# A change to a kernel

A Trainium2 kernel in Tile for eight cores. Each change is traced through the code before it is run; then its result is given, and at the end why.

## The inputs

From the reference program:

~~~python
D_MODEL = 1024
BATCH = 1
SEQ = 512
DEPTH = 1
N_GROUPS_A = 8
GROUP_DIM_A = 64
WIDTH_A = N_GROUPS_A * GROUP_DIM_A
CHUNK = 128
N_HEADS_B = 8
HEAD_DIM_B = 64
WIDTH_B = N_HEADS_B * HEAD_DIM_B
MOBA_BLOCK = 256
MOBA_TOPK = 3
Q_BLOCK = 64
ROPE_THETA = 10000.0
D_FF = 2816
CONV_WIDTH = 3
DEEPNORM_ALPHA = (2.0 * DEPTH) ** 0.25
DEEPNORM_BETA = (8.0 * DEPTH) ** -0.25
LN_EPS = 1e-5
PROJ_WIDTH = 2 * WIDTH_A + 3 * WIDTH_B + 2 * D_MODEL
kernel_name = "hybrid_sgu_moba_convffn_deepnorm"
_first_inputs = setup_float32
_narrow_inputs = setup_float32
~~~

The reference program's inputs, by name, type and shape, before any split over the cores:

~~~text
x: bfloat16 [1, 512, 1024]
w_in: bfloat16 [1, 1024, 4608]
b_gate: bfloat16 [1, 2048]
sgu_ln_g: bfloat16 [1, 512]
sgu_ln_b: bfloat16 [1, 512]
w_spatial: bfloat16 [1, 8, 128, 128]
b_spatial: bfloat16 [1, 8, 128]
w_branch_a: bfloat16 [1, 512, 1024]
w_branch_b: bfloat16 [1, 512, 1024]
w_out: bfloat16 [1, 1024, 1024]
ln1_g: bfloat16 [1, 1024]
ln1_b: bfloat16 [1, 1024]
w_up: bfloat16 [1, 1024, 5632]
conv_w: bfloat16 [1, 3, 5632]
conv_b: bfloat16 [1, 5632]
w_down: bfloat16 [1, 2816, 1024]
ln2_g: bfloat16 [1, 1024]
ln2_b: bfloat16 [1, 1024]
~~~

## The kernel

This version passes the check below. Lines that stand in the diff are not repeated here, as marked.

~~~python
import numpy as np
import ml_dtypes
from concourse import mybir
import concourse.bass as bass
ALU = mybir.AluOpType
ACTF = mybir.ActivationFunctionType
AX = mybir.AxisListType
BF = mybir.dt.bfloat16
F32 = mybir.dt.float32
G8 = [list(range(8))]
CORES = ("core_a", "core_b", "hbm")
# ... lines 12 to 182 stand in the diff
            nc.vector.bn_aggr(out=mv[:, t, :], in_=stv[:, :, t, :])
        ve = T([128, 4], F32, "ve")
# ... lines 185 to 201 stand in the diff
        vn = T([128, 4, 64], BF, "vn")
        for t in range(4):
            nc.vector.tensor_scalar(out=vn[:, t, :], in0=vu[:, t, 0:64], scalar1=mv[:, t, 0:1], scalar2=rs[:, t:t + 1],
                                    op0=ALU.subtract, op1=ALU.mult)
        nc.vector.tensor_mul(out=vn[:], in0=vn[:], in1=gs[:].unsqueeze(1).to_broadcast([128, 4, 64]))
# ... lines 207 to 275 stand in the diff
            ps_p = PS([128, 2], F32, "ps_p" + nm)
            nc.tensor.matmul(ps_p[:], lhsT=pair[:], rhs=s2[:], start=True, stop=True)
            mu = T([128, 2], F32, "mu" + nm)
# ... lines 279 to 321 stand in the diff
            nc.vector.tensor_mul(out=hd[:].rearrange("p r t -> p (r t)"), in0=ga[0:m, :], in1=cc[1][0:m, :])
# ... lines 323 to 339 stand in the diff
~~~

## The check

Each version is built for the chip and then run in the instruction-level simulator with its race detector on. The run must end, and the outputs must be finite and agree with the reference within bounds. A version can fail by a data race, a semaphore race, a deadlock, NaN or inf, wrong values, a read of memory that it has not written, or a refusal by the build. The simulator fills memory that was never written with NaN and refuses most reads of bytes that still belong to an earlier tile. Tile gives a tile its slot at its first write; tiles of one tag take their slots in the order in which the code first writes them, while other ready work may be reordered; a deadlock over slots is found when the kernel is built. The race detector takes semaphore waits and drains, with what follows from them, as order. Queue order serves between TensorE's matmuls and transposes, except in the row-tile case below; on another engine it does not order a compute instruction's write after an earlier compute instruction's read, whatever the distance. It also counts as data races, when nothing orders them, two engines on one PSUM bank and 32-partition quadrant, reads included; two matmuls from different row tiles of one tiling mode into one bank and quadrant; and two Pool instructions in which different Q7 cores both read or both write the same 16 partitions, the cores being counted from each operand's start partition. A wait on an engine's compute instruction covers its earlier compute instructions. Most reads of SBUF or PSUM bytes last written under another tensor's name are refused, padding included.

## Change 1, to the kernel above

~~~diff
--- before.py
+++ after.py
@@ -12,171 +12,224 @@
 ALPHA = 2.0 ** 0.25
 EPS = 1e-5
 NEG = -1e30
+DEPTH_Q = 4
 def input_shard_spec():
     return {
-        "x": (None, CORES, None),
         "sgu_ln_g": (None, CORES),
         "sgu_ln_b": (None, CORES),
         "w_spatial": (None, CORES, None, None),
         "b_spatial": (None, CORES, None),
+        "b_gate": (None, CORES),
     }
 def _consts():
     half = 32
     inv = 10000.0 ** (-np.arange(half, dtype=np.float64) / half)
-    ang = np.arange(512, dtype=np.float64)[:, None] * inv[None, :]
-    d = np.arange(64)
-    cos = np.cos(ang)[:, d % 32].T
-    sin = np.sin(ang)[:, d % 32].T
-    cos = np.concatenate([cos, cos], 0)
-    sin = np.concatenate([sin, sin], 0)
+    ang = (np.arange(512, dtype=np.float64)[:, None] * inv[None, :]).reshape(4, 128, 32).transpose(1, 0, 2)
+    cos, sin = np.cos(ang), np.sin(ang)
     ident = np.eye(128)
     p = np.arange(128)
     maskq = np.where(p[None, :] > p[:, None], NEG, 0.0)
     maskt = maskq.T
     tril_t = (p[:, None] <= p[None, :]).astype(np.float64)
-    perm = np.zeros((128, 128))
-    for blk in (0, 64):
-        for i in range(32):
-            perm[blk + 32 + i, blk + i] = -1.0
-            perm[blk + i, blk + 32 + i] = 1.0
     pair = 0.5 * ((p[:, None] % 64) == (p[None, :] % 64))
-    c1 = np.concatenate([ident, perm, cos, sin], 1)
+    c1 = np.concatenate([ident, cos.reshape(128, 128), sin.reshape(128, 128)], 1)
     c2 = np.concatenate([maskq, maskt, tril_t, pair], 1)
-    return c1.astype(ml_dtypes.bfloat16), c2.astype(ml_dtypes.bfloat16)
+    ind = np.zeros((8, 4, 128))
+    for v in range(4):
+        for h in range(2):
+            ind[2 * v + h, v, h * 64:(h + 1) * 64] = 1.0
+    return [a.astype(ml_dtypes.bfloat16) for a in (c1, c2, ind.reshape(8, 512))]
 def kernel(tc, ins, outs):
     nc = tc.nc
     out = outs[0]
-    c1_np, c2_np = _consts()
+    c1_np, c2_np, ind_np = _consts()
     c1_d = nc.inline_tensor(c1_np, name="const_one")
     c2_d = nc.inline_tensor(c2_np, name="const_two")
-    pid = nc.sync.partition_id()
-    with tc.sbuf_pool(name="sb", bufs=1) as sb, tc.psum_pool(name="ps", bufs=8) as pp:
+    ind_d = nc.inline_tensor(ind_np, name="const_ind")
+    with tc.sbuf_pool(name="sb", bufs=1) as sb, tc.psum_pool(name="ps", bufs=1) as pp:
         def T(shape, dt, name):
             return sb.tile(shape, dt, name=name)
-        def PS(shape, dt, name):
-            return pp.tile(shape, dt, name=name, tag="ps")
-        xs = T([64, 1024], BF, "xs")
-        nc.sync.dma_start(out=xs[:], in_=ins["x"][0])
-        c1 = T([128, 1280], BF, "c1")
+        def PS(shape, dt, name, tag="mm"):
+            return pp.tile(shape, dt, name=name, tag=tag, bufs={"mm": 4, "tr": 2, "acc": 2}[tag])
+        xb = T([128, 4, 1024], BF, "xb")
+        xin = ins["x"][0].rearrange("(t p) n -> p t n", p=128)
+        nc.sync.dma_start(out=xb[:, 0, :], in_=xin[:, 0, :])
+        c1 = T([128, 384], BF, "c1")
         nc.scalar.dma_start(out=c1[:], in_=c1_d[:])
-        ident, perm = c1[:, 0:128], c1[:, 128:256]
-        cos, sin = c1[:, 256:768], c1[:, 768:1280]
+        ident = c1[:, 0:128]
+        cosv = c1[:, 128:256].rearrange("p (t f) -> p t f", t=4)
+        sinv = c1[:, 256:384].rearrange("p (t f) -> p t f", t=4)
+        pid = nc.sync.partition_id()
         win = ins["w_in"][0].rearrange("(k p) n -> p k n", p=128)
+        w_va = T([128, 8, 128], BF, "w_va")
+        nc.sync.dma_start(out=w_va[:, :, 0:64], in_=win[:, :, bass.ds(pid * 64 + 512, 64)])
+        nc.sync.dma_start(out=w_va[:, :, 64:128], in_=win[:, :, bass.ds(pid * 64, 64)])
+        for t in range(1, 4):
+            nc.sync.dma_start(out=xb[:, t, :], in_=xin[:, t, :])
         w_qk = T([128, 8, 128], BF, "w_qk")
         nc.sync.dma_start(out=w_qk[:, :, 0:64], in_=win[:, :, bass.ds(pid * 64 + 1024, 64)])
         nc.sync.dma_start(out=w_qk[:, :, 64:128], in_=win[:, :, bass.ds(pid * 64 + 1536, 64)])
-        w_uv = T([128, 8, 192], BF, "w_uv")
-        nc.sync.dma_start(out=w_uv[:, :, 0:64], in_=win[:, :, bass.ds(pid * 64 + 512, 64)])
-        nc.sync.dma_start(out=w_uv[:, :, 64:128], in_=win[:, :, bass.ds(pid * 64, 64)])
-        nc.sync.dma_start(out=w_uv[:, :, 128:192], in_=win[:, :, bass.ds(pid * 64 + 2048, 64)])
-        w_g = T([128, 8, 2, 128], BF, "w_g")
-        nc.sync.dma_start(out=w_g[:, :, 0, :], in_=win[:, :, bass.ds(pid * 128 + 2560, 128)])
-        nc.sync.dma_start(out=w_g[:, :, 1, :], in_=win[:, :, bass.ds(pid * 128 + 3584, 128)])
+        w_v = T([128, 8, 64], BF, "w_v")
+        nc.sync.dma_start(out=w_v[:], in_=win[:, :, bass.ds(pid * 64 + 2048, 64)])
+        fifo = []
+        def bulk(o, i):
+            d = nc.sync.dma_start(out=o, in_=i)
+            if len(fifo) >= DEPTH_Q:
+                tc.add_manual_dep(d.ins, fifo[-DEPTH_Q].ins.name,
+                                  mybir.DependencyInfo(mybir.DependencyClass.Sync, mybir.DependencyReason.DATA),
+                                  reason="queue depth")
+            fifo.append(d)
         c2 = T([128, 512], BF, "c2")
-        nc.scalar.dma_start(out=c2[:], in_=c2_d[:])
+        bulk(c2[:], c2_d[:])
         maskq, maskt, trilt, pair_b = (c2[:, i * 128:(i + 1) * 128] for i in range(4))
         wsp = T([128, 128], BF, "wsp")
-        nc.gpsimd.dma_start(out=wsp[:], in_=ins["w_spatial"][0, 0])
+        nc.scalar.dma_start(out=wsp[:], in_=ins["w_spatial"][0, 0])
+        gs = T([128, 64], BF, "gs")
+        nc.scalar.dma_start(out=gs[:], in_=ins["sgu_ln_g"][0:1, :].to_broadcast([128, 64]))
+        bs_ = T([128, 64], BF, "bs_")
+        nc.scalar.dma_start(out=bs_[:], in_=ins["sgu_ln_b"][0:1, :].to_broadcast([128, 64]))
         rows = T([16, 352], BF, "rows")
         nc.vector.memset(rows[:], 0.0)
-        gs = T([128, 64], BF, "gs")
-        nc.gpsimd.dma_start(out=gs[:], in_=ins["sgu_ln_g"][0:1, :].to_broadcast([128, 64]))
-        bs_ = T([128, 64], BF, "bs_")
-        nc.gpsimd.dma_start(out=bs_[:], in_=ins["sgu_ln_b"][0:1, :].to_broadcast([128, 64]))
-        nc.sync.dma_start(out=rows[8:9, 0:128], in_=ins["b_gate"][0:1, bass.ds(pid * 128, 128)])
-        nc.sync.dma_start(out=rows[9:10, 0:128], in_=ins["b_gate"][0:1, bass.ds(pid * 128 + 1024, 128)])
-        nc.gpsimd.dma_start(out=rows[10:11, 0:128], in_=ins["b_spatial"][0])
-        nc.sync.dma_start(out=rows[0:3, :], in_=ins["conv_w"][0, :, bass.ds(pid * 352, 352)])
-        nc.sync.dma_start(out=rows[3:6, :], in_=ins["conv_w"][0, :, bass.ds(pid * 352 + 2816, 352)])
-        nc.sync.dma_start(out=rows[6:7, :], in_=ins["conv_b"][0:1, bass.ds(pid * 352, 352)])
-        nc.sync.dma_start(out=rows[7:8, :], in_=ins["conv_b"][0:1, bass.ds(pid * 352 + 2816, 352)])
+        nc.scalar.dma_start(out=rows[8:10, 0:128], in_=ins["b_gate"][0].rearrange("(g n) -> g n", g=2))
+        nc.scalar.dma_start(out=rows[10:11, 0:128], in_=ins["b_spatial"][0])
+        w_g = T([128, 8, 256], BF, "w_g")
+        for k in range(0, 8, 4):
+            bulk(w_g[:, k:k + 4, :], win[:, k:k + 4, bass.ds(pid * 256 + 2560, 256)])
+        w_a = T([128, 4, 1024], BF, "w_a")
+        wav = ins["w_branch_a"][0].rearrange("(k p) n -> p k n", p=128)
+        w_b = T([128, 4, 1024], BF, "w_b")
+        wbv = ins["w_branch_b"][0].rearrange("(k p) n -> p k n", p=128)
+        for k in range(4):
+            bulk(w_a[:, k, :], wav[:, k, :])
+        for k in range(4):
+            bulk(w_b[:, k, :], wbv[:, k, :])
         xr = T([128, 512], BF, "xr")
         for h in range(2):
-            nc.gpsimd.dma_start(out=xr[h * 64:(h + 1) * 64, :], in_=ins["x"][0, :, h * 512:(h + 1) * 512])
-        lnp = {}
-        for nm in ("ln1_g", "ln1_b", "ln2_g", "ln2_b"):
-            t = T([128, 512], BF, nm)
-            for h in range(2):
-                nc.gpsimd.dma_start(out=t[h * 64:(h + 1) * 64, :], in_=ins[nm][0:1, h * 512:(h + 1) * 512].to_broadcast([64, 512]))
-            lnp[nm] = t
-        w_a = T([128, 4, 1024], BF, "w_a")
-        nc.sync.dma_start(out=w_a[:], in_=ins["w_branch_a"][0].rearrange("(k p) n -> p k n", p=128))
-        w_b = T([128, 4, 1024], BF, "w_b")
-        nc.sync.dma_start(out=w_b[:], in_=ins["w_branch_b"][0].rearrange("(k p) n -> p k n", p=128))
+            bulk(xr[h * 64:(h + 1) * 64, :], ins["x"][0, bass.ds(pid * 64, 64), h * 512:(h + 1) * 512])
         w_o = T([128, 8, 1024], BF, "w_o")
-        nc.sync.dma_start(out=w_o[:], in_=ins["w_out"][0].rearrange("(k p) n -> p k n", p=128))
+        wov = ins["w_out"][0].rearrange("(k p) n -> p k n", p=128)
+        for k in range(8):
+            bulk(w_o[:, k, :], wov[:, k, :])
+        for i, (o, nm) in enumerate(((0, "conv_w"), (3, "conv_w"), (6, "conv_b"), (7, "conv_b"))):
+            off = 0 if i in (0, 2) else 2816
+            src = ins["conv_w"][0] if i < 2 else ins["conv_b"]
+            n = 3 if i < 2 else 1
+            nc.sync.dma_start(out=rows[o:o + n, :], in_=src[0:n, bass.ds(pid * 352 + off, 352)])
+        ind = T([8, 512], BF, "ind")
+        nc.scalar.dma_start(out=ind[:], in_=ind_d[:])
+        lnr = T([8, 512], BF, "lnr")
+        for v, nm in enumerate(("ln1_g", "ln1_b", "ln2_g", "ln2_b")):
+            nc.scalar.dma_start(out=lnr[2 * v:2 * v + 2, :], in_=ins[nm][0].rearrange("(h n) -> h n", h=2))
         w_up = T([128, 8, 704], BF, "w_up")
         wupr = ins["w_up"][0].rearrange("(k p) n -> p k n", p=128)
-        nc.sync.dma_start(out=w_up[:, :, 0:352], in_=wupr[:, :, bass.ds(pid * 352, 352)])
-        nc.sync.dma_start(out=w_up[:, :, 352:704], in_=wupr[:, :, bass.ds(pid * 352 + 2816, 352)])
+        for k in range(0, 8, 4):
+            for g in range(2):
+                bulk(w_up[:, k:k + 4, g * 352:(g + 1) * 352], wupr[:, k:k + 4, bass.ds(pid * 352 + 2816 * g, 352)])
         wdr = ins["w_down"][0].rearrange("(r f) n -> f r n", r=8)
         CH = [(0, 128), (128, 128), (256, 96)]
         w_d = []
         for c, (o, m) in enumerate(CH):
             t = T([m, 8, 1024], BF, f"w_d{c}")
-            for r0 in range(0, 8, 2):
-                nc.sync.dma_start(out=t[:, r0:r0 + 2, :], in_=wdr[o:o + m, r0:r0 + 2, :])
+            for r0 in range(8):
+                bulk(t[:, r0:r0 + 1, :], wdr[o:o + m, r0:r0 + 1, :])
             w_d.append(t)
+        V = T([128, 4, 65], BF, "V")
+        nc.gpsimd.memset(V[:, :, 64:65], 1.0)
+        nhalf = T([128, 4], F32, "nhalf")
+        nc.gpsimd.memset(nhalf[:], -0.5)
+        qkT = T([128, 2, 512], BF, "qkT")
+        nc.gpsimd.memset(qkT[64:128, :, :], 0.0)
         ones = T([128, 128], BF, "ones")
         nc.gpsimd.memset(ones[:], 1.0)
-        nhalf = T([128, 4], F32, "nhalf")
-        nc.gpsimd.memset(nhalf[:], -0.5)
-        qT = T([128, 512], BF, "qT")
-        kT = T([128, 512], BF, "kT")
-        nc.gpsimd.memset(qT[64:128, :], 0.0)
-        nc.gpsimd.memset(kT[64:128, :], 0.0)
-        V = T([128, 4, 65], BF, "V")
-        nc.gpsimd.memset(V[:, :, 64:65], 1.0)
         def bcast(name, o, i, kind, pat):
             with tc.collective(replica_groups=G8, shared_outs=[o], sems=1, stream=name) as cc:
                 (recv,) = cc.sems
                 inc = cc.remote_dma_broadcast_einops(o, i, remote_sem=recv, **{kind: pat})
                 cc.wait_inc(recv, inc, acquire=[o])
-        ps_x = PS([128, 8, 64], BF, "ps_x")
-        for k in range(8):
-            nc.tensor.transpose(ps_x[:, k, :], xs[:, k * 128:(k + 1) * 128], ident[0:64, 0:64])
-        xsT = T([128, 512], BF, "xsT")
-        nc.vector.tensor_copy(out=xsT[:], in_=ps_x[:].rearrange("p k t -> p (k t)"))
-        xT = T([128, 8, 8, 64], BF, "xT")
-        bcast("agx", xT[:], xsT[:].rearrange("p (k t) -> p k t", k=8), "repeat", "R p k t -> S p k R t")
-        xTv = xT[:].rearrange("p k r t -> p k (r t)")
-        ps_qk = PS([128, 512], F32, "ps_qk")
-        for k in range(8):
-            nc.tensor.matmul(ps_qk[:], lhsT=w_qk[:, k, :], rhs=xTv[:, k, :], start=k == 0, stop=k == 7)
-        qk = T([128, 512], BF, "qk")
-        nc.scalar.copy(out=qk[:], in_=ps_qk[:])
-        ps_rot = PS([128, 512], F32, "ps_rot")
-        nc.tensor.matmul(ps_rot[:], lhsT=perm, rhs=qk[:], start=True, stop=True)
-        qc = T([128, 512], BF, "qc")
-        nc.vector.tensor_mul(out=qc[:], in0=qk[:], in1=cos)
-        qs = T([128, 512], BF, "qs")
-        nc.vector.tensor_mul(out=qs[:], in0=ps_rot[:], in1=sin)
-        nc.vector.tensor_add(out=kT[0:64, :], in0=qc[64:128, :], in1=qs[64:128, :])
-        nc.vector.tensor_add(out=qT[0:64, :], in0=qc[0:64, :], in1=qs[0:64, :])
+        xT = T([128, 8, 512], BF, "xT")
         vu = T([128, 4, 128], BF, "vu")
-        for t2 in range(2):
-            ps_uv = PS([128, 2, 256], F32, f"ps_uv{t2}")
-            for t in range(2):
-                tt = t2 * 2 + t
-                for k in range(8):
-                    nc.tensor.matmul(ps_uv[:, t, 0:192], lhsT=xTv[:, k, tt * 128:tt * 128 + 128], rhs=w_uv[:, k, :],
-                                     start=(k == 0), stop=(k == 7))
-            nc.vector.tensor_copy(out=V[:, 2 * t2:2 * t2 + 2, 0:64], in_=ps_uv[:, :, 128:192])
-            nc.scalar.activation(out=vu[:, 2 * t2:2 * t2 + 2, :], in_=ps_uv[:, :, 0:128], func=ACTF.Gelu)
-        cw = []
-        for c, (o, m) in enumerate(CH):
-            ps_c = PS([128, 16], BF, f"ps_c{c}")
-            nc.tensor.transpose(ps_c[0:m, :], rows[:, o:o + m], ident[0:16, 0:16])
-            t = T([128, 16], F32, f"cw{c}")
-            nc.vector.tensor_copy(out=t[0:m, :], in_=ps_c[0:m, :])
-            cw.append(t)
-        bgh = T([128, 2], F32, "bgh")
-        nc.vector.tensor_scalar(out=bgh[:], in0=cw[0][:, 8:10], scalar1=0.5, scalar2=None, op0=ALU.mult)
         st = T([128, 4, 6], F32, "st")
         for t in range(4):
+            tok = slice(t * 128, t * 128 + 128)
+            for kh in range(2):
+                ps_x = PS([128, 4, 128], BF, f"ps_x{t}{kh}", "tr")
+                for k in range(4):
+                    kk = kh * 4 + k
+                    nc.tensor.transpose(ps_x[:, k, :], xb[:, t, kk * 128:(kk + 1) * 128], ident)
+                if kh == 0:
+                    nc.vector.tensor_copy(out=xT[:, kh * 4:kh * 4 + 4, tok], in_=ps_x[:])
+                else:
+                    nc.scalar.copy(out=xT[:, kh * 4:kh * 4 + 4, tok], in_=ps_x[:])
+            ps_vu = PS([128, 128], F32, f"ps_vu{t}")
+            for k in range(8):
+                nc.tensor.matmul(ps_vu[:], lhsT=xT[:, k, tok], rhs=w_va[:, k, :], start=k == 0, stop=k == 7)
+            nc.scalar.activation(out=vu[:, t, :], in_=ps_vu[:], func=ACTF.Gelu)
             nc.vector.bn_stats(out=st[:, t, :], in_=vu[:, t, 0:64])
         st_all = T([128, 8, 24], F32, "st_all")
         bcast("agst", st_all[:], st[:].rearrange("p a b -> p (a b)"), "repeat", "R p f -> S p R f")
+        qkr = T([128, 4, 2, 64], BF, "qkr")
+        for t2 in range(2):
+            tt = slice(t2 * 2, t2 * 2 + 2)
+            ps_qk = PS([128, 2, 128], F32, f"ps_qk{t2}")
+            for t in range(2):
+                tok = slice((t2 * 2 + t) * 128, (t2 * 2 + t) * 128 + 128)
+                for k in range(8):
+                    nc.tensor.matmul(ps_qk[:, t, :], lhsT=xT[:, k, tok], rhs=w_qk[:, k, :], start=k == 0, stop=k == 7)
+            qv = ps_qk[:].rearrange("p t (a f) -> p t a f", f=32)
+            rc = T([128, 2, 4, 32], BF, f"rc{t2}")
+            rsn = T([128, 2, 4, 32], BF, f"rsn{t2}")
+            nc.vector.tensor_mul(out=rc[:], in0=qv, in1=cosv[:, tt, :].unsqueeze(2).to_broadcast([128, 2, 4, 32]))
+            nc.vector.tensor_mul(out=rsn[:], in0=qv, in1=sinv[:, tt, :].unsqueeze(2).to_broadcast([128, 2, 4, 32]))
+            rc5 = rc[:].rearrange("p t (q h) f -> p (t q) h f", h=2)
+            rs5 = rsn[:].rearrange("p t (q h) f -> p (t q) h f", h=2)
+            o5 = qkr[:, tt, :, :].rearrange("p t q (h f) -> p (t q) h f", h=2)
+            nc.vector.tensor_sub(out=o5[:, :, 0, :], in0=rc5[:, :, 0, :], in1=rs5[:, :, 1, :])
+            nc.vector.tensor_add(out=o5[:, :, 1, :], in0=rc5[:, :, 1, :], in1=rs5[:, :, 0, :])
+            ps_q = PS([64, 2, 256], BF, f"ps_q{t2}", "tr")
+            for q in range(2):
+                for t in range(2):
+                    nc.tensor.transpose(ps_q[:, q, t * 128:t * 128 + 128], qkr[:, t2 * 2 + t, q, :], ident)
+            nc.scalar.copy(out=qkT[0:64, :, t2 * 256:t2 * 256 + 256], in_=ps_q[:])
+        qT, kT = qkT[:, 0, :], qkT[:, 1, :]
+        negm = T([128, 4], F32, "negm")
+        dg = T([128, 4, 128], BF, "dg")
+        def scores(i):
+            n = 128 * (i + 1)
+            ps_s = PS([128, 512], F32, f"ps_s{i}")
+            nc.tensor.matmul(ps_s[:, 0:n], lhsT=qT[:, i * 128:i * 128 + 128], rhs=kT[:, 0:n], start=True, stop=False, skip_group_check=True)
+            nc.tensor.matmul(ps_s[:, n - 128:n], lhsT=ident, rhs=maskq, start=False, stop=True, skip_group_check=True)
+            nc.vector.tensor_reduce(out=negm[:, i:i + 1], in_=ps_s[:, 0:n], axis=AX.X, op=ALU.max, negate=True)
+            nc.vector.tensor_scalar(out=dg[:, i, :], in0=ident, scalar1=negm[:, i:i + 1], scalar2=None, op0=ALU.mult)
+        order = (3, 2, 1, 0)
+        for i in order:
+            scores(i)
+        ps_v = PS([128, 4, 64], F32, "ps_v")
+        for t in range(4):
+            for k in range(8):
+                nc.tensor.matmul(ps_v[:, t, :], lhsT=xT[:, k, t * 128:t * 128 + 128], rhs=w_v[:, k, :], start=k == 0, stop=k == 7)
+        nc.scalar.copy(out=V[:, :, 0:64], in_=ps_v[:])
+        ps_y = PS([128, 4, 65], F32, "ps_y", "acc")
+        for i in order:
+            ps_t = PS([128, 4, 128], F32, f"ps_t{i}")
+            for j in range(i + 1):
+                nc.tensor.matmul(ps_t[:, j, :], lhsT=kT[:, j * 128:j * 128 + 128], rhs=qT[:, i * 128:i * 128 + 128],
+                                 start=j == 0, stop=False, skip_group_check=True)
+            nc.tensor.matmul(ps_t[:, i, :], lhsT=ident, rhs=maskt, start=False, stop=False, skip_group_check=True)
+            for j in range(i + 1):
+                nc.tensor.matmul(ps_t[:, j, :], lhsT=ones[:], rhs=dg[:, i, :], start=False, stop=j == i, skip_group_check=True)
+            pt = T([128, i + 1, 128], BF, f"pt{i}")
+            nc.scalar.activation(out=pt[:], in_=ps_t[:, 0:i + 1, :], func=ACTF.Exp, scale=0.125)
+            for j in range(i + 1):
+                nc.tensor.matmul(ps_y[:, i, :], lhsT=pt[:, j, :], rhs=V[:, j, :],
+                                 start=(j == 0 and i == order[0]), stop=(j == i), skip_group_check=True)
+        rinv = T([128, 4, 1], F32, "rinv")
+        nc.vector.reciprocal(out=rinv[:], in_=ps_y[:, :, 64:65])
+        yb = T([64, 4, 2, 64], BF, "yb")
+        for h in range(2):
+            hp = slice(h * 64, h * 64 + 64)
+            nc.vector.tensor_mul(out=yb[:, :, h, :], in0=ps_y[hp, :, 0:64], in1=rinv[hp].to_broadcast([64, 4, 64]))
+        yb_all = T([64, 8, 64], BF, "yb_all")
+        bcast("a2ayb", yb_all[:], yb[:].rearrange("p a b d -> p (a b) d"), "rearrange", "R p S f -> S p R f")
         mv = T([128, 4, 2], F32, "mv")
         stv = st_all[:].rearrange("p r (a b) -> p r a b", b=6)
         for t in range(4):
@@ -185,17 +238,7 @@
         nc.vector.tensor_scalar(out=ve[:], in0=mv[:, :, 1], scalar1=EPS, scalar2=None, op0=ALU.add)
         rs = T([128, 4], F32, "rs")
         nc.gpsimd.tensor_tensor(out=rs[:], in0=ve[:], in1=nhalf[:], op=ALU.pow)
-        gsend = T([128, 8, 2, 64], BF, "gsend")
-        for g in range(2):
-            ps_g = PS([128, 512], F32, f"ps_g{g}")
-            for k in range(8):
-                nc.tensor.matmul(ps_g[:], lhsT=w_g[:, k, g, :], rhs=xTv[:, k, :], start=k == 0, stop=k == 7)
-            nc.scalar.activation(out=gsend[:, :, g, :], in_=ps_g[:].rearrange("p (r t) -> p r t", r=8),
-                                 func=ACTF.Tanh, bias=bgh[:, g:g + 1], scale=0.5)
-        gall = T([128, 8, 2, 64], BF, "gall")
-        bcast("a2ag", gall[:].rearrange("p r a t -> p r (a t)"), gsend[:].rearrange("p r a t -> p r (a t)"),
-              "rearrange", "R p S f -> S p R f")
-        ps_w = PS([128, 128], BF, "ps_w")
+        ps_w = PS([128, 128], BF, "ps_w", "tr")
         nc.tensor.transpose(ps_w[:], wsp[:], ident)
         WT = T([128, 128], BF, "WT")
         nc.vector.tensor_mul(out=WT[:], in0=ps_w[:], in1=trilt)
@@ -207,69 +250,67 @@
         nc.vector.tensor_add(out=vn[:], in0=vn[:], in1=bs_[:].unsqueeze(1).to_broadcast([128, 4, 64]))
         ps_m = PS([128, 4, 64], F32, "ps_m")
         nc.tensor.matmul(ps_m[:], lhsT=WT[:], rhs=vn[:], start=True, stop=True)
+        cw = []
+        for c, (o, m) in enumerate(CH):
+            ps_c = PS([128, 16], BF, f"ps_c{c}", "tr")
+            nc.tensor.transpose(ps_c[0:m, :], rows[:, o:o + m], ident[0:16, 0:16])
+            t = T([128, 16], F32, f"cw{c}")
+            if c == 0:
+                bgh = T([128, 3], F32, "bgh")
+                nc.vector.tensor_copy(out=bgh[:], in_=ps_c[0:m, 8:11])
+                nc.vector.tensor_scalar(out=bgh[:, 0:2], in0=bgh[:, 0:2], scalar1=0.5, scalar2=None, op0=ALU.mult)
+            nc.vector.tensor_copy(out=t[0:m, 0:8], in_=ps_c[0:m, 0:8])
+            for s in (slice(3, 6), slice(7, 8)):
+                nc.vector.tensor_scalar(out=t[0:m, s], in0=t[0:m, s], scalar1=1.0 / ALPHA, scalar2=None, op0=ALU.mult)
+            cw.append(t)
         ya = T([64, 4, 2, 64], BF, "ya")
         for h in range(2):
             hp = slice(h * 64, h * 64 + 64)
-            nc.vector.scalar_tensor_tensor(out=ya[:, :, h, :], in0=ps_m[hp], scalar=cw[0][hp, 10:11], in1=vu[hp, :, 64:128],
+            nc.vector.scalar_tensor_tensor(out=ya[:, :, h, :], in0=ps_m[hp], scalar=bgh[hp, 2:3], in1=vu[hp, :, 64:128],
                                            op0=ALU.add, op1=ALU.mult)
         ya_all = T([64, 8, 64], BF, "ya_all")
         bcast("a2aya", ya_all[:], ya[:].rearrange("p a b d -> p (a b) d"), "rearrange", "R p S f -> S p R f")
-        negm = T([128, 4], F32, "negm")
-        dg = T([128, 512], BF, "dg")
-        for i in range(4):
-            n = 128 * (i + 1)
-            ps_s = PS([128, 512], F32, f"ps_s{i}")
-            nc.tensor.matmul(ps_s[:, 0:n], lhsT=qT[:, i * 128:i * 128 + 128], rhs=kT[:, 0:n], start=True, stop=False, skip_group_check=True)
-            nc.tensor.matmul(ps_s[:, n - 128:n], lhsT=ident, rhs=maskq, start=False, stop=True, skip_group_check=True)
-            nc.vector.tensor_reduce(out=negm[:, i:i + 1], in_=ps_s[:, 0:n], axis=AX.X, op=ALU.max, negate=True)
-            nc.vector.tensor_scalar(out=dg[:, i * 128:i * 128 + 128], in0=ident, scalar1=negm[:, i:i + 1], scalar2=None, op0=ALU.mult)
-        ps_y = PS([128, 4, 65], F32, "ps_y")
-        for j in range(4):
-            n = 512 - 128 * j
-            ps_t = PS([128, 512], F32, f"ps_t{j}")
-            nc.tensor.matmul(ps_t[:, 0:n], lhsT=kT[:, j * 128:j * 128 + 128], rhs=qT[:, j * 128:512], start=True, stop=False, skip_group_check=True)
-            nc.tensor.matmul(ps_t[:, 0:128], lhsT=ident, rhs=maskt, start=False, stop=False, skip_group_check=True)
-            nc.tensor.matmul(ps_t[:, 0:n], lhsT=ones[:], rhs=dg[:, j * 128:512], start=False, stop=True, skip_group_check=True)
-            pt = T([128, n], BF, f"pt{j}")
-            nc.scalar.activation(out=pt[:], in_=ps_t[:, 0:n], func=ACTF.Exp, scale=0.125)
-            for i in range(j, 4):
-                nc.tensor.matmul(ps_y[:, i, :], lhsT=pt[:, (i - j) * 128:(i - j) * 128 + 128], rhs=V[:, j, :],
-                                 start=(j == 0 and i == 0), stop=(j == i), skip_group_check=True)
-        rinv = T([128, 4, 1], F32, "rinv")
-        nc.vector.reciprocal(out=rinv[:], in_=ps_y[:, :, 64:65])
-        yb = T([64, 4, 2, 64], BF, "yb")
-        for h in range(2):
-            hp = slice(h * 64, h * 64 + 64)
-            nc.vector.tensor_mul(out=yb[:, :, h, :], in0=ps_y[hp, :, 0:64], in1=rinv[hp].to_broadcast([64, 4, 64]))
-        yb_all = T([64, 8, 64], BF, "yb_all")
-        bcast("a2ayb", yb_all[:], yb[:].rearrange("p a b d -> p (a b) d"), "rearrange", "R p S f -> S p R f")
+        gsend = T([128, 8, 2, 64], BF, "gsend")
+        for g in range(2):
+            ps_g = PS([128, 512], F32, f"ps_g{g}")
+            for k in range(8):
+                nc.tensor.matmul(ps_g[:], lhsT=w_g[:, k, g * 128:(g + 1) * 128], rhs=xT[:, k, :], start=k == 0, stop=k == 7)
+            nc.scalar.activation(out=gsend[:, :, g, :], in_=ps_g[:].rearrange("p (r t) -> p r t", r=8),
+                                 func=ACTF.Tanh, bias=bgh[:, g:g + 1], scale=0.5)
+        gall = T([128, 8, 2, 64], BF, "gall")
+        bcast("a2ag", gall[:].rearrange("p r a t -> p r (a t)"), gsend[:].rearrange("p r a t -> p r (a t)"),
+              "rearrange", "R p S f -> S p R f")
+        ga8 = gall[:].rearrange("p (b r) a t -> p b (r a) t", b=2)
         mm = []
         for nm, y_all, w in (("a", ya_all, w_a), ("b", yb_all, w_b)):
-            ps_yt = PS([128, 4, 64], BF, f"ps_yt{nm}")
+            ps_yt = PS([128, 4, 64], BF, f"ps_yt{nm}", "tr")
             yv = y_all[:].rearrange("p (c e) d -> p c (e d)", c=4)
             for c in range(4):
                 nc.tensor.transpose(ps_yt[:, c, :], yv[:, c, :], ident[0:64, 0:64])
             yT = T([128, 4, 64], BF, f"yT{nm}")
-            nc.vector.tensor_copy(out=yT[:], in_=ps_yt[:])
+            nc.vector.tensor_scalar(out=yT[:], in0=ps_yt[:], scalar1=0.5 / ALPHA, scalar2=None, op0=ALU.mult)
             ps_br = PS([128, 8, 64], F32, f"ps_br{nm}")
             for j in range(8):
                 for c in range(4):
                     nc.tensor.matmul(ps_br[:, j, :], lhsT=w[:, c, j * 128:j * 128 + 128], rhs=yT[:, c, :], start=c == 0, stop=c == 3)
             m = T([128, 8, 64], BF, f"m{nm}")
             gi = 0 if nm == "a" else 1
-            nc.vector.scalar_tensor_tensor(out=m[:], in0=gall[:, :, gi, :], scalar=1.0, in1=ps_br[:], op0=ALU.add, op1=ALU.mult)
+            nc.vector.scalar_tensor_tensor(out=m[:], in0=ga8[:, gi], scalar=1.0, in1=ps_br[:], op0=ALU.add, op1=ALU.mult)
             mm.append(m)
         mg = T([128, 8, 64], BF, "mg")
         nc.vector.tensor_add(out=mg[:], in0=mm[0][:], in1=mm[1][:])
         pair = T([128, 128], F32, "pair")
-        nc.vector.tensor_copy(out=pair[:], in_=pair_b)
-        xa = T([128, 512], F32, "xa")
-        nc.gpsimd.tensor_scalar(out=xa[:], in0=xr[:], scalar1=ALPHA, scalar2=None, op0=ALU.mult)
-        def layer_norm(ps, scale, res, g, b, o, nm):
-            r = T([128, 512], F32, "r" + nm)
-            nc.vector.scalar_tensor_tensor(out=r[:], in0=ps, scalar=scale, in1=res, op0=ALU.mult, op1=ALU.add)
+        nc.gpsimd.tensor_copy(out=pair[:], in_=pair_b)
+        lnp = []
+        for v in range(4):
+            ps_l = PS([128, 512], F32, f"ps_l{v}")
+            nc.tensor.matmul(ps_l[:], lhsT=ind[:, v * 128:(v + 1) * 128], rhs=lnr[:], start=True, stop=True)
+            t = T([128, 512], BF, f"lnp{v}")
+            nc.scalar.copy(out=t[:], in_=ps_l[:])
+            lnp.append(t)
+        def layer_norm(ps, g, b, o, nm):
             s6 = T([128, 6], F32, "s6" + nm)
-            nc.vector.bn_stats(out=s6[:], in_=r[:])
+            nc.vector.bn_stats(out=s6[:], in_=ps)
             s2 = T([128, 2], F32, "s2" + nm)
             nc.vector.bn_aggr(out=s2[:], in_=s6[:])
             nc.vector.scalar_tensor_tensor(out=s2[:, 1:2], in0=s2[:, 0:1], scalar=s2[:, 0:1], in1=s2[:, 1:2], op0=ALU.mult, op1=ALU.add)
@@ -279,43 +320,55 @@
             nc.vector.tensor_copy(out=mu[:], in_=ps_p[:])
             var = T([128, 1], F32, "var" + nm)
             nc.vector.scalar_tensor_tensor(out=var[:], in0=mu[:, 0:1], scalar=mu[:, 0:1], in1=mu[:, 1:2], op0=ALU.mult, op1=ALU.subtract)
-            nc.vector.tensor_scalar(out=var[:], in0=var[:], scalar1=-1.0, scalar2=EPS, op0=ALU.mult, op1=ALU.add)
+            nc.vector.tensor_scalar(out=var[:], in0=var[:], scalar1=-1.0, scalar2=EPS / ALPHA ** 2, op0=ALU.mult, op1=ALU.add)
             rstd = T([128, 1], F32, "rstd" + nm)
             nc.gpsimd.tensor_tensor(out=rstd[:], in0=var[:], in1=nhalf[:, 0:1], op=ALU.pow)
             t = T([128, 512], F32, "t" + nm)
-            nc.vector.scalar_tensor_tensor(out=t[:], in0=r[:], scalar=mu[:, 0:1], in1=g[:], op0=ALU.subtract, op1=ALU.mult)
-            nc.vector.scalar_tensor_tensor(out=o, in0=t[:], scalar=rstd[:], in1=b[:], op0=ALU.mult, op1=ALU.add)
-        ps_mix = PS([128, 512], F32, "ps_mix")
+            nc.vector.scalar_tensor_tensor(out=t[:], in0=ps, scalar=mu[:, 0:1], in1=g[:], op0=ALU.subtract, op1=ALU.mult)
+            for h in range(2):
+                s = slice(h * 256, h * 256 + 256)
+                nc.vector.scalar_tensor_tensor(out=o[h][:], in0=t[:, s], scalar=rstd[:], in1=b[:, s], op0=ALU.mult, op1=ALU.add)
+        ps_mix = PS([128, 512], F32, "ps_mix", "acc")
+        nc.tensor.matmul(ps_mix[:], lhsT=ident, rhs=xr[:], start=True, stop=False, skip_group_check=True)
         for k in range(8):
             for h in range(2):
                 nc.tensor.matmul(ps_mix[h * 64:(h + 1) * 64, :], lhsT=mg[:, k, :], rhs=w_o[:, k, h * 512:(h + 1) * 512],
-                                 start=k == 0, stop=k == 7)
-        x1 = T([128, 512], BF, "x1")
-        layer_norm(ps_mix[:], 0.5, xa[:], lnp["ln1_g"], lnp["ln1_b"], x1[:], "l1")
-        ps_xt = PS([128, 4, 2, 64], BF, "ps_xt")
-        for jj in range(4):
-            nc.tensor.transpose(ps_xt[:, jj, :, :].rearrange("p h t -> p (h t)"), x1[:, jj * 128:(jj + 1) * 128], ident)
-        x1s = T([128, 4, 2, 64], BF, "x1s")
-        nc.vector.tensor_copy(out=x1s[:], in_=ps_xt[:])
-        x1T = T([128, 8, 512], BF, "x1T")
-        bcast("agx1", x1T[:], x1s[:].rearrange("p j h t -> p (j h t)"), "repeat", "R p f -> S p R f")
-        x1Tv = x1T[:].rearrange("p r (j h t) -> p r j h t", j=4, h=2)
-        xa1 = T([128, 512], F32, "xa1")
-        nc.gpsimd.tensor_scalar(out=xa1[:], in0=x1[:], scalar1=ALPHA, scalar2=None, op0=ALU.mult)
+                                 start=False, stop=k == 7, skip_group_check=True)
+        x1 = [T([128, 256], BF, f"x1{h}") for h in range(2)]
+        layer_norm(ps_mix[:], lnp[0], lnp[1], x1, "l1")
+        x1Tv = []
+        for h in range(2):
+            ps_xt = PS([128, 2, 128], BF, f"ps_xt{h}", "tr")
+            for jj in range(2):
+                nc.tensor.transpose(ps_xt[:, jj, :], x1[h][:, jj * 128:(jj + 1) * 128], ident)
+            x1s = T([128, 256], BF, f"x1s{h}")
+            nc.vector.tensor_copy(out=x1s[:], in_=ps_xt[:].rearrange("p j t -> p (j t)"))
+            x1T = T([128, 8, 256], BF, f"x1T{h}")
+            bcast(f"agx1{h}", x1T[:], x1s[:], "repeat", "R p f -> S p R f")
+            x1Tv.append(x1T[:].rearrange("p r (j h t) -> p r j h t", j=2, h=2))
+        ps_f = PS([128, 512], F32, "ps_f", "acc")
+        for h in range(2):
+            nc.tensor.matmul(ps_f[:, h * 256:(h + 1) * 256], lhsT=ident, rhs=x1[h][:], start=h == 0, stop=False, skip_group_check=True)
         hid_all = []
         for c, (o, m) in enumerate(CH):
             cc = []
             for g in range(2):
                 ps_h = PS([128, 512], F32, f"ps_h{c}{g}")
-                for k in range(8):
-                    nc.tensor.matmul(ps_h[0:m, :], lhsT=w_up[:, k, g * 352 + o:g * 352 + o + m], rhs=x1Tv[:, :, k % 4, k // 4, :],
-                                     start=k == 0, stop=k == 7)
+                for n, (a, j, h) in enumerate((a, j, h) for a in range(2) for j in range(2) for h in range(2)):
+                    k = h * 4 + a * 2 + j
+                    nc.tensor.matmul(ps_h[0:m, :], lhsT=w_up[:, k, g * 352 + o:g * 352 + o + m], rhs=x1Tv[a][:, :, j, h, :],
+                                     start=n == 0, stop=n == 7)
                 ct = T([128, 512], F32, f"ct{c}{g}")
                 w3 = [cw[c][0:m, 3 * g + i:3 * g + i + 1] for i in range(3)]
                 nc.scalar.activation(out=ct[0:m, :], in_=ps_h[0:m, :], func=ACTF.Identity, bias=cw[c][0:m, 6 + g:7 + g], scale=w3[2])
                 nc.vector.scalar_tensor_tensor(out=ct[0:m, 1:512], in0=ps_h[0:m, 0:511], scalar=w3[1], in1=ct[0:m, 1:512], op0=ALU.mult, op1=ALU.add)
-                nc.vector.scalar_tensor_tensor(out=ct[0:m, 2:512], in0=ps_h[0:m, 0:510], scalar=w3[0], in1=ct[0:m, 2:512], op0=ALU.mult, op1=ALU.add)
-                cc.append(ct)
+                if g == 0:
+                    fin = ct
+                else:
+                    fin = T([128, 512], BF, f"cg{c}")
+                    nc.gpsimd.tensor_copy(out=fin[0:m, 0:2], in_=ct[0:m, 0:2])
+                nc.vector.scalar_tensor_tensor(out=fin[0:m, 2:512], in0=ps_h[0:m, 0:510], scalar=w3[0], in1=ct[0:m, 2:512], op0=ALU.mult, op1=ALU.add)
+                cc.append(fin)
             ga = T([128, 512], BF, f"ga{c}")
             nc.scalar.activation(out=ga[0:m, :], in_=cc[0][0:m, :], func=ACTF.Gelu)
             hd = T([m, 8, 64], BF, f"hd{c}")
@@ -323,17 +376,17 @@
             ha = T([m, 8, 64], BF, f"ha{c}")
             bcast(f"a2ah{c}", ha[:], hd[:], "rearrange", "R p S f -> S p R f")
             hid_all.append(ha)
-        ps_f = PS([128, 512], F32, "ps_f")
         for c in range(3):
             for r in range(8):
                 for h in range(2):
                     nc.tensor.matmul(ps_f[h * 64:(h + 1) * 64, :], lhsT=hid_all[c][:, r, :], rhs=w_d[c][:, r, h * 512:(h + 1) * 512],
-                                     start=(c == 0 and r == 0), stop=(c == 2 and r == 7))
-        yo = T([128, 512], BF, "yo")
-        layer_norm(ps_f[:], 1.0, xa1[:], lnp["ln2_g"], lnp["ln2_b"], yo[:], "l2")
-        y_all = T([128, 8, 512], BF, "y_all")
-        bcast("agy", y_all[:], yo[:], "repeat", "R p f -> S p R f")
+                                     start=False, stop=(c == 2 and r == 7), skip_group_check=True)
+        yo = [T([128, 256], BF, f"yo{h}") for h in range(2)]
+        layer_norm(ps_f[:], lnp[2], lnp[3], yo, "l2")
         ov = out[0].rearrange("(r t) n -> t r n", r=8)
-        for h in range(2):
-            eng = nc.sync if h == 0 else nc.scalar
-            eng.dma_start(out=ov[:, :, h * 512:(h + 1) * 512], in_=y_all[h * 64:(h + 1) * 64])
+        for q in range(2):
+            y_all = T([128, 8, 256], BF, f"y_all{q}")
+            bcast(f"agy{q}", y_all[:], yo[q][:], "repeat", "R p f -> S p R f")
+            for h in range(2):
+                eng = nc.sync if h == 0 else nc.scalar
+                eng.dma_start(out=ov[:, :, h * 512 + q * 256:h * 512 + q * 256 + 256], in_=y_all[h * 64:(h + 1) * 64])
~~~

### Trace

1. Hunks in order.
- Spec and constants: `x` leaves the shard spec and `b_gate` enters it. `perm` goes, cos and sin become [128, 4, 32], and an indicator `ind` appears.
- Loads: `xb` holds all of x. Weights go through `bulk` with `add_manual_dep`; gpsimd DMAs move to sync or scalar. PSUM tags become mm 4, tr 2, acc 2.
- `agx` goes: x is transposed locally. Rope runs token-major into `qkT`, and attention goes i-major in order 3, 2, 1, 0.
- Gates: 256 contiguous columns per core, `ga8` view, `bgh` [128, 3].
- Residuals enter PSUM through identity matmuls; branches and EPS are scaled by ALPHA. LN parameters come by matmul. `x1`, `x1T`, `yo` and `y_all` split into halves. `cg{c}` is BF with a Pool copy.

2. Does the gate layout still match? `w_g` takes `pid * 256 + 2560`; the last core ends at 7*256+2560+256 = 4608 = PROJ_WIDTH. The `b_gate` shard is 2048/8 = 256 values, and `rearrange("(g n) -> g n", g=2)` gives 2x128 for rows 8 and 9. On the receiver `gall[p, r, a, t]` has feature r*256 + a*128 + p; `"p (b r) a t -> p b (r a) t"` gives b=0 from cores 0 to 3, with index r*2+a running over 8 blocks of 128. That matches `ps_br[:, j, :]`. For r=5, a=1: feature 1408, so b=1, block 3. Values agree.

3. Local transposes. `xin` is [128, 4, 1024], as x is now whole on each core. For t=0, kh=0, k=0..3, blocks 0 to 3 land in `ps_x` (1 KiB), and VectorE writes `xT[:, 0:4, 0:128]`; kh=1 goes through ScalarE from another bank. For t=3 the columns are 384:512. Each `ps_x` has one reader, so two slots cycle.

4. Rope. `ang` transposed gives [p, t, f] for token t*128+p. `qv` splits 128 into a=(q h), f=32. Sub gives lo*cos - hi*sin; add gives hi*cos + lo*sin. The removed `perm` had -1 at [blk+32+i, blk+i], the same signs. `ps_q` is [64, 2, 256]; two transposes per q fill tokens 0:128 and 128:256. `qkT[0:64, :, t2*256:...]` matches in shape. Are partitions 64:128 written? `nc.gpsimd.memset(qkT[64:128, :, :], 0.0)` writes all of them under the same name.

5. Accumulation bits in `ps_t`. i=3: j=0 starts and clears the 2 KiB bank's bits; j=1..3 meet clear bits and overwrite; mask adds at j=3; `ones` with `dg[:, 3, :]` adds to each j. i=0: one column block, start, mask, add. The Trainium skill's PSUM page says exactly this for a lone first_mm in a bank: later groups on disjoint columns overwrite. `ps_y` starts only at i=3, j=0; i=2, 1, 0 then overwrite their own 65 columns. Could i=2 run before the clear? The tracker of one tensor's bank keeps TensorE pairs in queue order, and the start is written first. Closed.

6. Residual in PSUM. `ps_mix` gets identity times `xr` over 128 partitions with start, then 64-partition column tiles with start=False, which add. `lhsT=mg[:, k, :]` has K=128, so the row tile is the same. In `ps_f`, h=0 starts on columns 0:256 and h=1 overwrites 256:512, because the clear covered the whole bank; later matmuls add over 512 columns. c=2 has K=96 starting at partition 0, the same row position, as in the former group.

7. Scaling. LN of (ALPHA*x + y) with EPS equals LN of (x + y/ALPHA) with EPS/ALPHA². `yT` carries 0.5/ALPHA, replacing the former scale 0.5. In the FFN only the value half is divided: cw slices 3:6 and 7:8, used by g=1 as `3 * g + i` and `6 + g`. The gelu half keeps columns 0:3 and 6. Values agree. Is any cw column read unwritten? Reads reach 7, writes cover 0:8; b_spatial moved to `bgh[:, 2]`, filled from `ps_c[0:m, 8:11]`.

8. Halved x1. `x1[a]` column jj*128+c on partition h*64+t is feature h*512 + a*256 + jj*128 + c, so k = h*4 + a*2 + j. The loop uses that formula: a=0, j=0, h=1 gives k=4; the last, a=1, j=1, h=1, gives 7. Output columns `h * 512 + q * 256` agree.

9. LN parameters. `lnr` rows 2v and 2v+1 hold halves; `ind` sends row 2v+h to partitions h*64 onward. K=8, all eight rows written. bn_stats and the subtraction read one PSUM operand each.

10. `cg{c}`: Pool copies `ct[0:m, 0:2]`, SBUF only, after column 1 was updated; VectorE writes 2:512. All 512 columns are written before `hd`. Both accesses start at partition 0.

11. Slots and deadlock. Banks: 4+2+2 = 8. mm order: ps_vu, ps_qk, ps_s, ps_v, ps_t, ps_m, ps_g, ps_br, ps_l, ps_p, ps_h, ps_p; each tile's readers depend only on earlier writes. The tr order has `ps_c` waiting for conv DMAs, which depend on no PSUM. acc: `ps_f` takes the slot of `ps_y`, read by `rinv` and `yb`, which come earlier.

12. `bulk`: each DMA names the one four earlier. If the edge makes `d` wait on it, the chain runs forward and cannot close. The argument order, object then name, fits the dependent instruction holding a name; a reverse edge would be a cycle. The diff alone does not settle this, but the reason text "queue depth" agrees with the forward sense. All destinations are separate tiles, so no release is awaited.

13. SBUF. Per partition: weights w_a, w_b, w_o, w_up, w_d, w_g, w_va, w_qk, w_v come to 8192*2+16384+11264+49152+4096+2048*2+1024 = 102400. xb and xT 16384; the two x1T and two y_all 16384; ct 12288; cg, ga, hd, ha 12288; lnp and t 8192. These make 167936. The rest (c1, c2, rows, xr, ind, lnr, qkT, rc, rsn, pt, exchange tiles, m, mg, x1, x1s, yo and small ones) adds about 34500, near 202500 in all. The Trainium skill's SBUF page gives about 208 KiB, 212992. The removed r, xa, xa1, xsT, qk, qc and qs offset the growth. It fits by roughly 10 KB.

14. HWDGE moves: the loads taken from gpsimd are plain copies or source broadcasts with no cast, which the Trainium skill's DMA page allows from SP or ACT. Every use of `pid` is on sync. `rows` is memset first, and the DMAs to its rows follow as tracked writes.

15. Weighing: no value error, missing writer or slot cycle was found. The riskiest new access is the start=False accumulation of `ps_f` and `ps_mix` over identity residuals; `start=h==0` with the whole-bank clear closes it. The remaining doubt is the manual dependency's direction and the split collectives' builder checks. The forecast is a pass.

Verdict before the run: it passes the check (chance of passing: 79 in 100).

### Result

The version passed the check.

## Why change 1 passed

A near version deadlocked:

~~~text
concourse.bass_interp.DeadlockException: Deadlock detected!
Tile ps_v_387 (needed by I-388, InstMatmult from kernel.py::209) is waiting for a slot of tag 'mm' of pool 'ps' (bufs=4); all of that tag's slots are held by ps_s0_382, ps_s1_377, ps_s2_372, ps_s3_367.
If the tiles on a line above must be live at the same time, raise bufs= for their tag or give some of them another tag.
Core 0, ins I-118, InstDMACopy from kernel.py::76 deadlocked waiting for instruction I-135, InstDMACopy from kernel.py::76 to complete in instruction I-118
Core 0, ins I-130, InstDMACopy from kernel.py::76 deadlocked waiting for instruction I-136, InstDMACopy from kernel.py::76 to complete in instruction I-130
[cut]
~~~

From that version to this one:

~~~diff
--- before.py
+++ after.py
@@ -76,5 +76,5 @@
             d = nc.sync.dma_start(out=o, in_=i)
             if len(fifo) >= DEPTH_Q:
-                tc.add_manual_dep(fifo[-DEPTH_Q].ins, d.ins.name,
+                tc.add_manual_dep(d.ins, fifo[-DEPTH_Q].ins.name,
                                   mybir.DependencyInfo(mybir.DependencyClass.Sync, mybir.DependencyReason.DATA),
                                   reason="queue depth")
~~~

The near version broke in the throttle inside `bulk`. From the fifth call on, it ties each DMA to the one four calls before it through `tc.add_manual_dep(d.ins, fifo[-DEPTH_Q].ins.name, ...)`. With that argument order the newer DMA waits for the older one, so every edge points back to a DMA already issued on `nc.sync` and no cycle can form.

The near version differs only in swapping the two instructions. Its message gives the direction: I-118 was "waiting for instruction I-135", and I-130 for I-136, all from `bulk`'s `dma_start`. An older DMA waited for a newer one. The older DMA cannot run until the newer one completes, and the message shows I-118 and I-130 both still waiting.

The `mm` line is likely the consequence. I-118 is likely the first bulk load, `c2`. `maskq` is a slice of `c2`, and the second matmul of every `ps_s` reads it. The four `ps_s` tiles then keep all four slots and `ps_v` gets none. In the passing version `c2` has no predecessor, since `len(fifo) >= DEPTH_Q` is false for it, and the same four slots drain.

The deciding rule, that the first argument is the instruction that waits, comes from the message.

On a chip. No chip run of this version is shown, and a pass in the simulator leaves that open.

The trace in hindsight. Step 12 decided it: it held that forward edges cannot close and that "a reverse edge would be a cycle". It took the direction from the argument order, "object then name", and the text "queue depth", and said itself that the diff does not settle it; the near version's message does. Step 12 is false in "All destinations are separate tiles": 49 bulk DMAs fill 10 tiles, for example eight into `w_o`. They write disjoint slices of tiles that are each allocated once, so its conclusion about releases stands. Step 11 kept the slots apart from `bulk`, though every `ps_s` needs `maskq` from its first DMA. Step 15 called the `ps_f` and `ps_mix` accumulation the riskiest new access and left the edge direction as a remaining doubt; the near run shows that the wrong direction alone is enough to fail. The pass settles both doubts left there, the direction and the builder's acceptance of the split collectives. The step 13 sums recount correctly. Step 1 is too broad in "Weights go through `bulk`": `w_va`, `w_qk` and `w_v` are loaded by plain `nc.sync.dma_start` calls before `bulk` is defined, so the throttle does not touch them.

To carry over. When manual dependencies throttle DMAs on one issuing engine, establish which argument is the instruction that waits, and check that it waits for an earlier-issued DMA; then follow the first throttled load to the PSUM tiles whose matmuls need it.
